# Layer-boundary rework: third split-weight slot, relocated squares and shared sum, later mean-square matmul and reordered layer-end work on ACT and DVE

A Trainium2 kernel in raw Bass, reviewed for correctness before it was run.

## The reference

~~~python
import jax, jax.numpy as jnp
from jax import lax
import numpy as np
D_MODEL = 1024
BATCH = 1
SEQ = 512
DEPTH = 2
CHUNK = 64
HEAD_DIM = 64
ROPE_THETA = 10000.0
RMS_EPS = 1e-6
A_Q_HEADS = 8
A_KV_HEADS = 2
A_WINDOW = 128
A_WINDOW_CHUNKS = A_WINDOW // CHUNK
B_HEADS = 4
B_LEFT_CHUNKS = 8
REL_CLIP = 128
C_HEADS = 4
C_BLOCK = 128
D_FF = 2816
CONV_WIDTH = 3
A_Q = A_Q_HEADS * HEAD_DIM
A_KV = A_KV_HEADS * HEAD_DIM
B_HD = B_HEADS * HEAD_DIM
C_HD = C_HEADS * HEAD_DIM
IN_SPLITS = [A_Q, A_KV, A_KV, B_HD, B_HD, B_HD, C_HD, C_HD, C_HD, C_HEADS]
N_IN = sum(IN_SPLITS)
N_BRANCH = 3
kernel_name = "hybrid_gated_swa_chunkrel_fox_convglu"
def rmsnorm(x, g):
    xf = x.astype(jnp.float32)
    y = xf * lax.rsqrt(jnp.mean(xf * xf, axis=-1, keepdims=True) + RMS_EPS)
    return (y * g.astype(jnp.float32)).astype(x.dtype)
def rope(t, pos):
    d = t.shape[-1]
    inv = ROPE_THETA ** (-jnp.arange(0, d, 2, dtype=jnp.float32) / d)
    ang = pos[:, None] * inv[None, :]
    cos, sin = jnp.cos(ang)[:, None, :], jnp.sin(ang)[:, None, :]
    tf = t.astype(jnp.float32)
    t1, t2 = tf[..., : d // 2], tf[..., d // 2:]
    return jnp.concatenate([t1 * cos - t2 * sin, t2 * cos + t1 * sin], axis=-1).astype(t.dtype)
def chunk_band(t, n_prev):
    b, s, h, d = t.shape
    nc = s // CHUNK
    tc = t.reshape(b, nc, CHUNK, h, d)
    tp = jnp.pad(tc, ((0, 0), (n_prev, 0), (0, 0), (0, 0), (0, 0)))
    return jnp.concatenate([tp[:, j:j + nc] for j in range(n_prev + 1)], axis=2)
def band_valid(nc, n_prev):
    c = jnp.arange(nc)[:, None]
    kk = jnp.arange((n_prev + 1) * CHUNK)[None, :]
    return (c - n_prev + kk // CHUNK) >= 0
def swa_sink_attention(q, k, v, sinks):
    b, s, hq, d = q.shape
    nc = s // CHUNK
    g = hq // A_KV_HEADS
    n_prev = A_WINDOW_CHUNKS - 1
    qc = q.reshape(b, nc, CHUNK, A_KV_HEADS, g, d)
    kb, vb = chunk_band(k, n_prev), chunk_band(v, n_prev)
    logits = jnp.einsum('bnqhgd,bnkhd->bnhgqk', qc, kb).astype(jnp.float32) * (d ** -0.5)
    valid = band_valid(nc, n_prev)
    logits = jnp.where(valid[None, :, None, None, None, :], logits, -jnp.inf)
    sink = jnp.broadcast_to(sinks.astype(jnp.float32).reshape(1, 1, A_KV_HEADS, g, 1, 1),
                            logits.shape[:-1] + (1,))
    probs = jax.nn.softmax(jnp.concatenate([logits, sink], axis=-1), axis=-1)[..., :-1]
    out = jnp.einsum('bnhgqk,bnkhd->bnqhgd', probs.astype(v.dtype), vb)
    return out.reshape(b, s, hq * d)
def chunk_relpos_attention(q, k, v, rel_table):
    b, s, h, d = q.shape
    nc = s // CHUNK
    n_prev = B_LEFT_CHUNKS
    kw = (n_prev + 1) * CHUNK
    qc = q.reshape(b, nc, CHUNK, h, d)
    kb, vb = chunk_band(k, n_prev), chunk_band(v, n_prev)
    logits = jnp.einsum('bnqhd,bnkhd->bnhqk', qc, kb).astype(jnp.float32) * (d ** -0.5)
    rel = jnp.arange(CHUNK)[:, None] + n_prev * CHUNK - jnp.arange(kw)[None, :]
    idx = jnp.clip(rel, -REL_CLIP, REL_CLIP) + REL_CLIP
    bias = rel_table.astype(jnp.float32)[:, idx]
    logits = logits + bias[None, None]
    valid = band_valid(nc, n_prev)
    logits = jnp.where(valid[None, :, None, None, :], logits, -jnp.inf)
    probs = jax.nn.softmax(logits, axis=-1)
    out = jnp.einsum('bnhqk,bnkhd->bnqhd', probs.astype(v.dtype), vb)
    return out.reshape(b, s, h * d)
def forgetting_attention(q, k, v, log_f):
    b, s, h, d = q.shape
    nb = s // C_BLOCK
    F = jnp.cumsum(log_f, axis=1)
    Fk = F.transpose(0, 2, 1)
    qb = q.reshape(b, nb, C_BLOCK, h, d).transpose(1, 0, 2, 3, 4)
    Fqb = F.reshape(b, nb, C_BLOCK, h).transpose(1, 0, 3, 2)
    starts = jnp.arange(nb) * C_BLOCK
    key_pos = jnp.arange(s)
    def block(args):
        q_blk, Fq, t0 = args
        logits = jnp.einsum('bqhd,bshd->bhqs', q_blk, k).astype(jnp.float32) * (d ** -0.5)
        logits = logits + Fq[..., None] - Fk[:, :, None, :]
        qpos = t0 + jnp.arange(C_BLOCK)
        logits = jnp.where(key_pos[None, :] <= qpos[:, None], logits, -jnp.inf)
        p = jax.nn.softmax(logits, axis=-1)
        return jnp.einsum('bhqs,bshd->bqhd', p.astype(v.dtype), v)
    out = lax.map(block, (qb, Fqb, starts))
    return out.transpose(1, 0, 2, 3, 4).reshape(b, s, h * d)
def hybrid_mixer(xn, w_in, b_f, sinks, rel_table, w_gate, b_gate, w_br_a, w_br_b, w_br_c, w_out):
    b, s, _ = xn.shape
    u = xn @ w_in
    offs = [int(o) for o in np.cumsum(IN_SPLITS)[:-1]]
    qa, ka, va, qb, kb, vb, qc, kc, vc, fc = jnp.split(u, offs, axis=-1)
    pos = jnp.arange(s, dtype=jnp.float32)
    hd = HEAD_DIM
    qa = rope(qa.reshape(b, s, A_Q_HEADS, hd), pos)
    ka = rope(ka.reshape(b, s, A_KV_HEADS, hd), pos)
    ya = swa_sink_attention(qa, ka, va.reshape(b, s, A_KV_HEADS, hd), sinks)
    yb = chunk_relpos_attention(qb.reshape(b, s, B_HEADS, hd), kb.reshape(b, s, B_HEADS, hd),
                                vb.reshape(b, s, B_HEADS, hd), rel_table)
    log_f = jax.nn.log_sigmoid((fc + b_f).astype(jnp.float32))
    yc = forgetting_attention(qc.reshape(b, s, C_HEADS, hd), kc.reshape(b, s, C_HEADS, hd),
                              vc.reshape(b, s, C_HEADS, hd), log_f)
    gates = jax.nn.sigmoid(xn @ w_gate + b_gate).reshape(b, s, N_BRANCH, D_MODEL)
    merged = (gates[:, :, 0] * (ya @ w_br_a) + gates[:, :, 1] * (yb @ w_br_b)
              + gates[:, :, 2] * (yc @ w_br_c))
    return merged @ w_out
def conv_glu_ffn(xn, w_up, conv_w, conv_b, w_down):
    h = xn @ w_up
    s = h.shape[1]
    hp = jnp.pad(h, ((0, 0), (CONV_WIDTH - 1, 0), (0, 0)))
    hc = conv_b
    for j in range(CONV_WIDTH):
        hc = hc + hp[:, j:j + s] * conv_w[j]
    gate, up = jnp.split(hc, 2, axis=-1)
    return (jax.nn.silu(gate) * up) @ w_down
def setup_inputs(seed: int = 0) -> dict:
    key = jax.random.key(seed)
    ks = jax.random.split(key, 20)
    f32 = jnp.float32
    def nrm(k, shape, scale):
        return jax.random.normal(k, shape, f32) * scale
    L = DEPTH
    return {
        "x": nrm(ks[0], (BATCH, SEQ, D_MODEL), 1.0),
        "norm1_g": 1.0 + nrm(ks[1], (L, D_MODEL), 0.02),
        "w_in": nrm(ks[2], (L, D_MODEL, N_IN), D_MODEL ** -0.5),
        "b_f": 3.0 + nrm(ks[3], (L, C_HEADS), 0.5),
        "sinks": nrm(ks[4], (L, A_Q_HEADS), 0.5),
        "rel_bias": nrm(ks[5], (L, B_HEADS, 2 * REL_CLIP + 1), 0.1),
        "w_gate": nrm(ks[6], (L, D_MODEL, N_BRANCH * D_MODEL), D_MODEL ** -0.5),
        "b_gate": nrm(ks[7], (L, N_BRANCH * D_MODEL), 0.02),
        "w_br_a": nrm(ks[8], (L, A_Q, D_MODEL), A_Q ** -0.5),
        "w_br_b": nrm(ks[9], (L, B_HD, D_MODEL), B_HD ** -0.5),
        "w_br_c": nrm(ks[10], (L, C_HD, D_MODEL), C_HD ** -0.5),
        "w_out": nrm(ks[11], (L, D_MODEL, D_MODEL), D_MODEL ** -0.5),
        "norm2_g": 1.0 + nrm(ks[12], (L, D_MODEL), 0.02),
        "w_up": nrm(ks[13], (L, D_MODEL, 2 * D_FF), D_MODEL ** -0.5),
        "conv_w": nrm(ks[14], (L, CONV_WIDTH, 2 * D_FF), CONV_WIDTH ** -0.5),
        "conv_b": nrm(ks[15], (L, 2 * D_FF), 0.02),
        "w_down": nrm(ks[16], (L, D_FF, D_MODEL), D_FF ** -0.5),
        "final_g": 1.0 + nrm(ks[17], (D_MODEL,), 0.02),
    }
def reference(x, norm1_g, w_in, b_f, sinks, rel_bias, w_gate, b_gate, w_br_a, w_br_b, w_br_c,
              w_out, norm2_g, w_up, conv_w, conv_b, w_down, final_g):
    h = x
    for l in range(DEPTH):
        h = h + hybrid_mixer(rmsnorm(h, norm1_g[l]), w_in[l], b_f[l], sinks[l], rel_bias[l],
                             w_gate[l], b_gate[l], w_br_a[l], w_br_b[l], w_br_c[l], w_out[l])
        h = h + conv_glu_ffn(rmsnorm(h, norm2_g[l]), w_up[l], conv_w[l], conv_b[l], w_down[l])
    return rmsnorm(h, final_g)
_drawn_inputs = setup_inputs
def setup_inputs(seed=0):
    import zlib
    import numpy as np
    out = dict(_drawn_inputs(seed))
    spreads = {}
    factors = {'norm1_g': 5.404,
     'sinks': 8.0,
     'rel_bias': 6.722,
     'b_gate': 8.0,
     'norm2_g': 2.786,
     'final_g': 2.873}
    for name, (base, spread) in spreads.items():
        noise = np.random.default_rng([zlib.crc32(name.encode()), seed]).standard_normal(out[name].shape)
        drawn = base * np.exp(spread * noise) if base else spread * noise
        out[name] = __import__('jax').numpy.asarray(drawn.astype(out[name].dtype))
    for name, factor in factors.items():
        out[name] = (out[name] * factor).astype(out[name].dtype)
    return out
~~~

## The kernel before

This version passed the check below.

Parts that the change does not touch are left out, as marked.

~~~python
from contextlib import ExitStack
import concourse.bass as bass
import numpy as np
from concourse import mybir
F32 = mybir.dt.float32
F32R = mybir.dt.float32r
ACT = mybir.ActivationFunctionType
ALU = mybir.AluOpType
P = 128
L = 2
S = 512
D = 1024
C = D // P
T = S // P
HD = 64
Q_SCALE = HD ** -0.5
EPS = 1e-6
A_PAIRS, B_PAIRS, C_PAIRS = 4, 2, 2
PAIRS = A_PAIRS + B_PAIRS + C_PAIRS
REL_CLIP = 128
D_FF = 2816
FF = D_FF // P
ACT2 = 12
KP = FF // 2
STAGE_UNIT = 55
RING = KP + 5
FIRST_PASS, SECOND_PASS = ("p1", "p5", "p6", "p4"), ("p7", "p2", "p3")
FIRST_ENDS = ("p1", "p6", "p5", "p4")
NEG = -1e30
LOWEST = -3e38
WARM = 19
RAW = 4
SPL = 2
SLOT = 8 * P
WIN = [("win", i) for i in range(10)] + [("vg", j) for j in range(C // 2)] + [("win", i) for i in range(10, 14)]
GATES = [u for b in range(3) for p in range(C // 2)
         for u in (("gate", b, 2 * p), ("gate", b, 2 * p + 1), ("proj", b, p))]
WOUT = [("wout", m) for m in range(C)]
MIX = WIN + GATES + WOUT
NMIX = len(MIX)
NUP = 2 * FF
UNITS = NMIX + NUP
PROJ_K = (A_PAIRS, B_PAIRS, C_PAIRS)
PROJ_K0 = (0, A_PAIRS, A_PAIRS + B_PAIRS)
Q_WIN = {0: 0, 1: 1, 2: 2, 3: 3, 6: 4, 7: 5, 10: 6, 11: 7}
K_WIN = {4: 0, 8: 1, 9: 2, 12: 3, 13: 4}
V_WIN = {5: 0}
ROPE = [0, 1, 2, 3, 4]
V_AT = {7: 0}
RT_COLS_AT = 8
AUG_AT = 15
F_ROW = (64, 0, 96, 32)
REL_AT = 14
F_AT = (3, 2)
MEAN_AT = (1, 0)
CHUNK = 64
CHUNKS = S // CHUNK
A_STEPS = [(g, c) for g in range(A_PAIRS // 2) for c in range(CHUNKS)]
NA = len(A_STEPS)
STEPS = A_STEPS + [(p, t, s) for p in range(A_PAIRS, PAIRS) for t in range(T) for s in range(2)]
NSTEP = len(STEPS)
GROUPS = NSTEP // 8
TURN, PV = 3, 4
NPROB = TURN + 1
SPLIT_QK = [[("qa", 0, 0, 0), ("qa", 1, 0, 0), ("ka", 0, 0, 0), ("ka", 0, 1, 0)], [("qa", 2, 0, 0), ("qa", 3, 0, 0)]]
SPLIT_QK += [[("q", p, s, s) for s in range(2)] + [("k", p - 3, s, to) for s in range(2) for to in (s, 1 - s)]
             for p in range(A_PAIRS, PAIRS)]
QK_AT = [sum(len(x) for x in SPLIT_QK[:p]) for p in range(GROUPS + 1)]
QK_UNIT = 6
BURSTS = [4 * b + 3 for b in range(NA // 4)] + [NA + 8 * b + 7 for b in range(B_PAIRS + C_PAIRS)]
# ... lines 71 to 94 left out
AHEAD, INSIDE, GMIX = groups_of_mixer()
NBANK = 4
# ... lines 97 to 99 left out
LAST_W = {"p1": 0, "p5": S, "p6": 2 * S, "p4": 3 * S, "p2": 0, "p3": S, "p7": 2 * S}
LAST_X = {"p1": 0, "p6": H2, "p5": 2 * H2, "p4": 3 * H2, "p2": 0, "p7": H2, "p3": 2 * H2}
SPLITS_1 = ("w01", "x01", "x2", "w23", "x3")
SPLITS_2 = ("w2", "x01", "w01", "x2")
NEEDS = {"p1": "x01", "p5": "x2", "p6": "w23", "p4": "x3", "p7": "x01", "p2": "w01", "p3": "x2"}
# ... lines 105 to 122 left out
FOLDS = [(x, t) for x in ("u", "v") for t in range(2)]
LATE_FOLDS = [[], [("v22", t) for t in range(2)]]
END_FOLDS = [(x, t) for t in range(2) for x in ("c21", "c22")]
FOLD_AT = [{x: i + 1 for i, x in enumerate(FOLDS + late + END_FOLDS)} for late in LATE_FOLDS]
COPIES = [(x, t) for x in ("w", "u", "v", "c21") for t in range(2)]
COPY_AT = {x: i + 1 for i, x in enumerate(COPIES)}
TILE_AT = {(x, t): 2 * i + t + 1 for i, x in enumerate(("p7", "p2", "p3")) for t in range(2)}
NSPLIT = split_at(2 * KP - 1, "x2")
NPRODUCT = product_at(2 * KP - 3, "p3")
LAST_ORDER = (2, 3, 0, 1)
OUT_ORDER = ((2, 1, 1), (2, 0, 1), (3, 1, 2), (0, 1, 3), (3, 0, 2), (1, 1, 4))
# ... lines 134 to 150 left out
CONST_AT, CONST_COLS = {}, 0
# ... lines 152 to 155 left out
def rotary_table():
    inv = np.float32(10000.0) ** (-np.arange(0, HD, 2, dtype=np.float32) / np.float32(HD))
    ang = np.arange(S, dtype=np.float32)[None, :] * inv.astype(np.float32)[:, None]
    rows = np.tile(ang, (P // (HD // 2), 1)).astype(np.float64)
# ... lines 160 to 171 left out
TURNED = max(turned_at(i) + width(i) for i in range(NSTEP))
def unit_cols(u):
    return PROJ_K[u[1]] * 2 * P if u[0] == "proj" else SLOT
def raw_slot(n):
    return n % RAW if n < NMIX else (n - NMIX) % RAW
RAW_PER_LAYER = [sum(1 for n in range(UNITS) if raw_slot(n) == s) for s in range(RAW)]
RAW_AT_FFN = [sum(1 for n in range(NMIX) if raw_slot(n) == s) for s in range(RAW)]
# ... lines 179 to 183 left out
def build(nc, A):
    with ExitStack() as ctx:
        def sb(name, shape, dt=F32):
            return ctx.enter_context(nc.sbuf_tensor(name, shape, dt))
        def under(name, shape, dt):
            with nc.sbuf_tensor(name, shape, dt) as t:
                return t
        def ps(name):
            return ctx.enter_context(nc.psum_tensor(name, [P, S], F32))
        def sem(name):
            return ctx.enter_context(nc.semaphore(name))
# ... lines 195 to 241 left out
        sums = sb("sums", [P, 8])
        sink_e = sb("sink_e", [P, 8])
        rsum = sb("rsum", [P, 8])
        nsink = sb("nsink", [P, 4])
        hi_f = hg[:, 0].bitcast(F32)
        x_in = q[:, :, :].rearrange("p c s -> p (c s)").rearrange("p (t d) -> p t d", t=T)
        out_st = x_in
        sq = [probT[:, i, 0:S] for i in range(2)]
        ssum = prob[2]
        f_lin, f_aux, f_min, f_cum = prob[0], prob[1], prob[2], probT[:, 0, 0:S]
        y_sum = [[prob[t][:, :] for t in range(T)], [rel[:, t, :] for t in range(T)]]
        y_left = [y_sum[0][t] for t in range(T)]
        y_right = [y_sum[1][t] for t in range(T)]
        y_gained = [out_st[:, t, 0:S] for t in range(T)]
        gain_row, junk = tab[:, :, :].rearrange("p i s -> p (i s)"), tmp[0][:, :]
        rot, vt = tmp, tmp[1]
        q_st = [act2[:, p] for p in range(PAIRS)]
        f_part = [act2[0:4, PAIRS - 1, i, :] for i in range(2)]
        acc = [q[:, m, :] for m in range(6)] + [k[:, 0, :], v[:, 0].rearrange("p t d -> p (t d)")]
        MERGED_AT = [0, 1, 2, 3, 4, 5, 8, 9]
# ... lines 262 to 273 left out
        HP = S + 2
# ... lines 275 to 486 left out
        def _(sp):
# ... lines 488 to 516 left out
            def load_next_first(l):
                sp.wait_ge(last_l, split_no(l, 2 * KP - 3, "w01"))
                sp.dma_start(raw[:, 0, :], A["w_in"][l + 1, 0]).then_inc(raw_in[0], 16)
            def load_up(l, f, s, chunk):
                back = RAW if not isinstance(f, int) or f >= 2 else 2
                wait_alone(sp, "sp", w_lo.sem, w_lo.at(l, NMIX + f - back))
                sp.dma_start(raw[:, s, :], A["w_up"][l, dsl(chunk, 1)].rearrange("u p n -> p (u n)")).then_inc(raw_in[s], 16)
            def load_up_pair(l, j, jj):
                f = 2 * j
# ... lines 526 to 549 left out
            def load_down(l):
                for q_ in range(2 * KP):
                    if q_ < 2:
                        sp.wait_ge(w_lo.sem, w_lo.at(l, NMIX + NUP - 3 + 2 * q_))
                    elif q_ == 2:
                        sp.wait_ge(used.sem, used.at(l, NMIX + NUP - 1))
# ... lines 556 to 599 left out
        @block.tensor
        def _(pe):
            mm = nc.tensor.matmul
            pe.sem_inc(used.sem, used.head)
            pe.sem_inc(turned.sem, turned.head)
            pe.sem_inc(pv.sem, pv.head)
            pe.sem_inc(scores.sem, scores.head)
            pe.sem_inc(v_turn.sem, v_turn.head)
            def split_mm(out, col, s, xhi, xlo, start, stop, m=P):
                a, b = whi[:, s, col:col + m], wlo[:, s, col:col + m]
                mm(out, a, xhi, start=start, stop=False)
                mm(out, a, xlo, start=False, stop=False)
                return mm(out, b, xhi, start=False, stop=stop)
            def first_mm(out, col, s, xhi, xlo, start, stop, i):
                a, b = whi[:, s, col:col + P], wlo[:, s, col:col + P]
                mm(out, a, xhi, start=start, stop=False)
                mm(out, b, xhi, start=False, stop=False)
                pe.wait_ge(hg_lo.sem, hg_lo.at(0, i - C))
                return mm(out, a, xlo, start=False, stop=stop)
            def token_mm(out, col, s, xhi, xlo, start, stop):
                a, b = whi[:, s, col:col + S], wlo[:, s, col:col + S]
                mm(out, xhi, a, start=start, stop=False)
                mm(out, xhi, b, start=False, stop=False)
                return mm(out, xlo, a, start=False, stop=stop)
            def bank_free(l, g):
                if g < NBANK:
                    pe.wait_ge(h_new.sem, h_new.at(l, g - NBANK))
                else:
                    sig, e = freed[g - NBANK]
                    pe.wait_ge(sig.sem, sig.at(l, e))
            def mean_squares(l, e):
                if (l, e) == (0, 0):
                    pe.wait_ge(ssum_done.sem, ssum_done.at(l, e * C - 1))
                    mm(bank_t[:, :], mean, ssum[:, :], start=True, stop=True).then_inc(ms.sem, 1)
                    return
                pe.wait_ge(ssum_lo.sem, ssum_lo.at(l, e))
# ... lines 636 to 750 left out
                if u[0] in ("win", "gate"):
                    return [(0, c * P, hg[:, 0, c, :], hg[:, 1, c, :], c == 0, c == C - 1) for c in range(C)]
                if u[0] == "wout":
                    return [(0, c * P, act2[:, MERGED_AT[c], 0, :], act2[:, MERGED_AT[c], 1, :], c == 0, c == C - 1)
                            for c in range(C)]
                n, c0 = PROJ_K[u[1]], PROJ_K0[u[1]]
                return [(i, c * 2 * P + i * P, act2[:, c0 + c, 0, :], act2[:, c0 + c, 1, :], c == 0, c == n - 1)
                        for i in range(2) for c in range(n)]
            def mixer_unit(l, n):
                u, s = MIX[n], n % SPL
                tiles = mixer_tiles(u)
                steps = N_STEPS[n]
                if (l, n) == (0, 1):
                    pe.wait_ge(second_lo, 1)
                elif l > 0 or n > 0:
                    pe.wait_ge(w_lo.sem, w_lo.at(l, n))
                else:
                    pe.wait_ge(half_lo, 1)
                done = 0
                for i, (gi, col, xhi, xlo, start, stop) in enumerate(tiles):
# ... lines 771 to 776 left out
                    if l == 0 and n < 2 and i == C // 2:
                        pe.wait_ge(w_lo.sem, w_lo.at(l, n))
                    if u[0] == "proj" and i == 0:
                        pe.wait_ge(y_lo.sem, y_lo.at(l, PROJ_K0[u[1]] + PROJ_K[u[1]] - 1))
                    if u == ("wout", 0):
                        pe.wait_ge(m_lo.sem, m_lo.at(l, i))
                    if (l, n) == (0, 0):
                        last = first_mm(bank[INSIDE[n][gi] % 4][:, :], col, s, xhi, xlo, start, stop, i)
                    elif u[0] == "vg":
                        last = token_mm(bank[INSIDE[n][gi] % 4][:, :], col, s, xhi, xlo, start, stop)
                    else:
                        last = split_mm(bank[INSIDE[n][gi] % 4][:, :], col, s, xhi, xlo, start, stop)
                    if (l, n, i) == (0, 2, C // 2):
                        pe.wait_ge(const_in, 16)
                        mean_squares(l, 0)
                    if i == len(tiles) - 1:
                        last.then_inc(used.sem, 1)
                    elif stop:
                        last.then_inc(v_mm.sem if u[0] == "vg" else group.sem, 1)
                    while done < steps and (i + 1) * (steps + 1) >= (done + 1) * len(tiles) and i < len(tiles) - 1:
                        attention_step(l, STEP0[n] + done)
                        done += 1
# ... lines 799 to 809 left out
            def up_pair(l, j, jj, first):
                f = 2 * j
                for i in range(2):
                    pe.wait_ge(w_lo.sem, w_lo.at(l, NMIX + f + i))
                    if not isinstance(j, int) or j >= 2:
                        before = (hp, 2 * j + i - NBANK)
# ... lines 816 to 847 left out
            def down(l):
# ... lines 849 to 854 left out
                for q_ in range(2 * KP - 2):
                    for x in order_of(q_):
# ... lines 857 to 862 left out
                        for t in range(2):
# ... lines 864 to 869 left out
                            if q_ == KP - 1 and t == 0:
                                last.then_inc(tile_a, 1)
                        last.then_inc(last_p, 1)
                ends = (2 * KP - 2, 2 * KP - 1)
                for x in SECOND_PASS:
# ... lines 875 to 882 left out
            def first_units(l):
                for m in range(6):
                    turn_back(l - 1, m)
                for n in range(2):
                    pe.wait_ge(w_lo.sem, w_lo.at(l, n))
                for c in range(C - 2):
                    for n in range(2):
# ... lines 890 to 893 left out
                    for c in range(C - 2, C):
                        last = chunk_mm(l, n, c)
                    last.then_inc(used.sem, 1)
            pe.wait_ge(wf_zero, 2)
            for _ in range(WARM):
                mm(bank_t[0:32, 0:2 * P], blank[:, 0:32], blank[:, :], start=True, stop=True)
            for l in range(L):
                if l > 0:
                    first_units(l)
                    mean_squares(l, 0)
                for n in range(0 if l == 0 else 2, NMIX):
                    ahead(l, n)
                    mixer_unit(l, n)
                for j in range(2):
                    up_pair(l, j, j, j == 0)
                    if (l, j) == (L - 1, 1):
                        pe.wait_ge(rms.sem, rms.at(l, 1))
                        pe.wait_ge(fin_diff, 1)
                        turn_residual(bank_s, 4, 2).then_inc(fin_tr, 1)
# ... lines 913 to 917 left out
        def _(act):
# ... lines 919 to 921 left out
            def split_hi(l, n, s, r, arrived, cols):
                act.wait_ge(raw_in[r], arrived)
                act.wait_ge(used.sem, used.at(l, n - SPL))
                fn(whi[:, s, 0:cols], raw[:, r, 0:cols], ACT.Copy).then_inc(w_hi.sem, 1)
            def split_hi_mixer(l, n):
                split_hi(l, n, n % SPL, raw_slot(n), raw_value(l, n), unit_cols(MIX[n]))
            def split_hi_ffn(l, f, r, cols):
                split_hi(l, NMIX + f, r % SPL, r, raw_value_ffn(l, f, r), cols)
            def gained_hi(m, row, ready):
                act.wait_ge(h_new.sem, ready)
                fn(hg[:, 0, m, :], h[:, m, :], ACT.Copy, scale=gain(row, m)).then_inc(hg_hi.sem, 1)
            def square(m, ready, free_sq):
                act.wait_ge(h_new.sem, ready)
                if free_sq is not None:
                    act.wait_ge(ssum_done.sem, free_sq)
                fn(sq[m % 2][:, :], h[:, m, :], ACT.Square).then_inc(sq_done.sem, 1)
            def norm_chunk(l, e, m):
                row, ready = 2 * l + 1 + e, h_new.at(l, e * C + m)
                free_sq = ssum_done.at(l, e * C + m - 2) if m >= 2 else None
                if m < C - 1:
                    gained_hi(m, row, ready)
                square(m, ready, free_sq)
                if m == C - 1:
                    gained_hi(m, row, ready)
            def sum_hi(l, e):
                act.wait_ge(ssum_done.sem, ssum_done.at(l, e * C - 1))
                fn(ssum_r[:, 0, :], ssum[:, :], ACT.Copy).then_inc(ssum_hi.sem, 1)
            def root(l, e):
                act.wait_ge(ms.sem, ms.at(l, e))
                fn(rt[:, :], bank_t[:, :], ACT.Sqrt, bias=eps).then_inc(rms.sem, 1)
            def load_x(c):
# ... lines 953 to 957 left out
            def first_hi(c):
                act.wait_ge(x_in_s[c], 16)
                fn(hg[:, 0, c, :], h[:, c, :], ACT.Copy, scale=gain(0, c)).then_inc(hg_hi.sem, 1)
            def first_square(c):
                if c >= 2:
                    act.wait_ge(ssum_done.sem, c - 1)
                to = ssum if c == 0 else sq[c % 2]
                fn(to[:, :], h[:, c, :], ACT.Square).then_inc(sq_done.sem, 1)
            act.wait_ge(half_in, 16)
            fn(whi[:, 0, 0:SLOT // 2], first[:, 0:SLOT // 2], ACT.Copy).then_inc(half_hi, 1)
            for c in range(C):
                first_hi(c)
                if c == 3:
                    act.wait_ge(raw_in[0], 16)
                    fn(whi[:, 0, SLOT // 2:SLOT], raw[:, 0, SLOT // 2:SLOT], ACT.Copy).then_inc(w_hi.sem, 1)
            act.dma_start(conv[:, :], A["conv"]).then_inc(late_in, 16)
            def forget_abs(l):
# ... lines 975 to 983 left out
            def forget_hi(l):
                act.wait_ge(f_sum.sem, f_sum.at(l, 0))
                fn(f_part[0], f_cum[0:4, :], ACT.Copy).then_inc(f_hi.sem, 1)
            def split_qk_hi(l, item):
                kind, c, s, to = item
# ... lines 989 to 991 left out
                if kind == "qa":
                    fn(qa_rows(c, 0), q[:, c, :].rearrange("p (c n) -> p c n", n=CHUNK), ACT.Copy).then_inc(qk_hi.sem, 1)
                elif kind == "ka":
                    fn(ka_st[:, s, 0, :], k[:, 0, :], ACT.Copy, scale=own_half[:, s:s + 1]).then_inc(qk_hi.sem, 1)
                elif kind == "q":
                    if c >= A_PAIRS + B_PAIRS:
                        fn(fq[r, 2 * (c - A_PAIRS - B_PAIRS) + s, :], q[r, c, :], ACT.Copy)
                    fn(q_st[c][r, s, :], q[r, c, :], ACT.Copy).then_inc(qk_hi.sem, 1)
                else:
                    fn(k_st(c, s)[to * HD:(to + 1) * HD, 0, :], k[r, c, :], ACT.Copy).then_inc(qk_hi.sem, 1)
            def step_exp_a(l, i):
                _, c = STEPS[i]
# ... lines 1004 to 1019 left out
            def step_copy(l, i):
                w, at = width(i), turned_at(i)
                act.wait_ge(turned.sem, turned.at(l, i))
                if i < NA:
                    if i % 4 == 0:
                        act.wait_ge(pv.sem, pv.at(l, max(-1, i // 4 - 2)))
                    fn(probT[:, :, at:at + P], pair(bank_t[:, 0:w]), ACT.Copy).then_inc(p_t.sem, 1)
                    return
                if i % 8 == 0:
                    act.wait_ge(pv.sem, pv.at(l, A_PAIRS + (i - NA) // 8 - 1))
                fn(probT[:, i % 2, at:at + w], bank_t[:, 0:w], ACT.Copy).then_inc(p_t.sem, 1)
            def branch_hi(l, p):
                act.wait_ge(pv.sem, pv.at(l, p))
# ... lines 1033 to 1075 left out
            def conv_tap2(l, i, jj, pair):
                act.wait_ge(hp.sem, hp.at(l, 2 * pair + i))
                act.wait_ge(glu.sem, glu.at(l, pair - 2))
                fn(cv[i][jj], hpad[i][jj][:, 2:HP], ACT.Identity, scale=cpar(l, i * FF + pair, 2),
                   bias=cpar(l, i * FF + pair, 3)).then_inc(tap2.sem, 1)
            def up_pair(l, j, jj, before, store=None):
                f = 2 * j
                if not (isinstance(j, int) and j == 0):
# ... lines 1084 to 1095 left out
            def residual_in():
                act.wait_ge(fin_tr, 1)
                for t in range(2):
                    fn(y_sum[1][2 + t], bank_s[t][:, :], ACT.Copy).then_inc(fin_res, 1)
            def last_hi(l, q_, what):
                if slot_of(q_) > 1 and last_before(q_, slot_of) is None:
                    act.wait_ge(last_l, split_no(l, KP + (8 if slot_of(q_) == 3 else 4), "x2"))
                elif q_ >= 2:
                    before = last_before(q_, slot_of)
                    x = {"w01": "p5", "x01": "p6", "x2": "p5", "w23": "p4", "x3": "p4"}[what] if q_ < KP else order_of(before)[-1]
                    act.wait_ge(last_p, product_no(l, before, x))
                elif what[0] == "w":
                    act.wait_ge(used.sem, used.at(l, NMIX + NUP - (2 if (q_, what) == (0, "w01") else 1)))
# ... lines 1109 to 1118 left out
                if (q_, what) == (0, "x01"):
                    act.wait_ge(staged_out, 16 * KP * (l + 1))
                fn(last_to(q_, what, 0), last_from(q_, what), ACT.Copy).then_inc(last_h, 1)
            def load_staged(l, p):
                wait_alone(act, "act", staged_out, 16 * (p + l * KP))
# ... lines 1124 to 1127 left out
            def copy_out(l, x):
                to, source = {"w": (w_sum, "p1"), "u": (u_sum, "p6"), "v": (v_sum, "p5"), "c21": (c21_of[l], "p4")}[x]
                for t in range(2):
                    if x == "u":
                        act.wait_ge(fold, fold_no(l, "u", t))
                    elif t == 0:
                        act.wait_ge(tile_a, tile_a_no(l, source))
                    else:
                        act.wait_ge(last_p, product_no(l, KP - 1, source))
                    fn(to[t], bank_of[source][t][:, :], ACT.Copy).then_inc(copied, 1)
            def down(l):
                for q_ in range(2 * KP):
# ... lines 1140 to 1145 left out
                    if q_ == 2:
                        gated(l, FF - 1, 1)
                        fn(stat[:, 1, 0:1], eps, ACT.Sqrt)
                    if q_ == KP:
                        for x in ("u", "v", "c21"):
                            copy_out(l, x)
            def end_out(l, x, t):
                act.wait_ge(tile_b, tile_no(l, x, t))
                fn(y_back[x == "p3"][t], bank_of[x][t][:, :], ACT.Copy).then_inc(ends_out, 1)
            def layer_end(l):
                end_out(l, "p2", 0)
                for n in range(2):
                    if n == 0:
                        act.wait_ge(last_p, product_no(l, 2 * KP - 4, "p3"))
                    split_hi_mixer(l + 1, n)
                    end_out(l, ("p2", "p3")[n], 1 - n)
                end_out(l, "p3", 1)
                for m in range(C):
                    norm_chunk(l, 1, m)
            for l in range(L):
                for n in range(NMIX):
                    if n + 1 == NMIX:
                        split_hi_ffn(l, 0, 0, SLOT)
                    elif (l, n) == (0, 0):
                        act.wait_ge(second_in, 16)
                        fn(whi[:, 1, 0:SLOT // 2], raw[:, 1, 0:SLOT // 2], ACT.Copy).then_inc(second_hi, 1)
                        act.wait_ge(raw_in[1], 16)
                        fn(whi[:, 1, SLOT // 2:SLOT], raw[:, 1, SLOT // 2:SLOT], ACT.Copy).then_inc(w_hi.sem, 1)
                    elif (n > 1 if l > 0 else n not in (1, 2)):
                        split_hi_mixer(l, n + 1)
                    if l == 0 and n == 0:
                        for c in range(C):
                            first_square(c)
                            if c == 3:
                                split_hi_mixer(l, 2)
                        act.wait_ge(const_in, 16)
                        fn(stat[:, 1, 0:1], eps, ACT.Sqrt)
                    if n == MEAN_AT[l]:
                        act.wait_ge(const_in, 16)
                        if l == 0:
                            split_hi_mixer(l, n + 2)
                        else:
                            sum_hi(l, 0)
                            split_hi_mixer(l, 2)
                        root(l, 0)
                        if l == 0:
                            after(l, 0)
                    if n > 0 and (l, n) != (0, 1):
                        after(l, n - 1)
                    if n == F_AT[l] + 1:
                        forget_abs(l)
                        forget_exp(l)
                    if n == F_AT[l] + 2:
# ... lines 1199 to 1215 left out
                up_pair(l, 1, 1, True)
                act.wait_ge(ssum_done.sem, ssum_done.at(l, C - 1))
                load_staged(l, 1)
                up_pair(l, 2, 0, True)
# ... lines 1220 to 1229 left out
            def square_left(i, t):
# ... lines 1231 to 1234 left out
                else:
                    act.wait_ge(tile_b, tile_no(L - 1, "p2", t))
                fn(junk, y_left[t], ACT.Square, accum_out=mx[:, t:t + 1]).then_inc(fin_left, 1)
            def square_right(i, t):
                if t > 1:
                    act.wait_ge(fold, fold_no(L - 1, "c22", t - 2))
                else:
                    act.wait_ge(tile_b, tile_no(L - 1, "p3", t))
                if i > 0:
                    act.wait_ge(fin_sq, i)
                fn(junk_r, y_right[t], ACT.Square, accum_out=nmx[:, t:t + 1]).then_inc(fin_sq, 1)
            def root_of(i, t):
                act.wait_ge(fin_bias, i + 1)
# ... lines 1248 to 1263 left out
            for i, t in enumerate((1, 0)):
                act.wait_ge(fin_rec, T)
                fn(out_st[:, t, 0:S], y_gained[t], ACT.Copy, scale=stat[:, 1, t:t + 1]).then_inc(o_fin_a, 1)
                act.wait_ge(o_fin_a, i + 1)
                act.dma_start(A["out"][0, t * P:(t + 1) * P, 0:S], out_st[:, t, 0:S]).then_inc(stored, 16)
        @block.vector
        def _(dve):
# ... lines 1271 to 1566 left out
            def last_lo(l, q_, what):
                dve.wait_ge(last_h, split_no(l, q_, what))
                ve.tensor_tensor(last_to(q_, what, 1), last_from(q_, what), last_to(q_, what, 0).bitcast(F32),
                                 ALU.subtract).then_inc(last_l, 1)
            def weight_sums(l, p, at):
                b11, t1, t2, t4, t3 = [at[:, i * S:(i + 1) * S] for i in range(5)]
                wait_alone(dve, "dve", staged_in, 16 * (p + l * KP) + 16)
                ve.tensor_tensor(t3, t2, t1, ALU.subtract).then_inc(w_sums, 1)
                wait_alone(dve, "dve", w_sums, 4 * (p + l * KP) + 1)
                ve.tensor_tensor(t1, t1, b11, ALU.subtract).then_inc(w_sums, 1)
                wait_alone(dve, "dve", w_sums, 4 * (p + l * KP) + 2)
                ve.tensor_tensor(t2, t2, t1, ALU.subtract).then_inc(w_sums, 1)
                wait_alone(dve, "dve", w_sums, 4 * (p + l * KP) + 3)
                ve.tensor_tensor(t4, t4, t2, ALU.subtract).then_inc(w_sums, 1)
            def activation_sums(l, p):
                wait_alone(dve, "dve", glu.sem, glu.at(l, 2 * p + 1))
                ve.tensor_tensor(s1_of(p), x_quarter(p, Q_S2), x_quarter(p, Q_A22), ALU.add).then_inc(pair_sum, 1)
                wait_alone(dve, "dve", pair_sum, 2 * (p + l * KP) + 1)
                ve.tensor_tensor(x_quarter(p, Q_S2), s1_of(p), x_quarter(p, Q_A11), ALU.subtract).then_inc(pair_sum, 1)
            def second_activations(l, p):
                dve.wait_ge(last_l, split_no(l, p, "x3"))
                four = x_four[:, p, :, :]
                ve.tensor_tensor(four[:, Q_A11:Q_A22 + 1:Q_A22, :], four[:, Q_A12:Q_A22 + 1, :],
                                 four[:, Q_S2:Q_S2 + 1, :].to_broadcast([P, 2, H2]), ALU.subtract).then_inc(x_sums, 1)
            def residual_difference(i):
                if i == 0:
                    wait_alone(dve, "dve", sq_done.sem, sq_done.at(L - 1, C - 1))
                wait_alone(dve, "dve", hg_hi.sem, hg_hi.at(L - 1, C - 1))
                if i > 0:
# ... lines 1596 to 1598 left out
                to = (h[:, 4:8, last_tokens], h[:, 4:8, first_tokens], h[:, 0:4, last_tokens])[i]
                ve.tensor_tensor(to, to, base, ALU.subtract).then_inc(fin_diff, 1)
            def fold_in(l, x, t):
                if x == "u":
                    if t == 0:
                        dve.wait_ge(tile_a, tile_a_no(l, "p6"))
                    else:
                        dve.wait_ge(last_p, product_no(l, KP - 1, "p6"))
                    dve.wait_ge(copied, copy_no(l, "w", t))
                    to = with_ = bank_of["p6"][t][:, :]
# ... lines 1609 to 1621 left out
                else:
                    dve.wait_ge(tile_b, tile_no(l, "p7", t))
                    to = with_ = c21_of[l][t]
                    what = bank_of["p7"][t][:, :]
                ve.tensor_tensor(to, with_, what, ALU.add).then_inc(fold, 1)
            def down(l):
                for q_ in range(2 * KP):
# ... lines 1629 to 1644 left out
                        fold_in(l, "v", 0)
                        fold_in(l, "v", 1)
                    if q_ == KP + 3:
                        for x, t in LATE_FOLDS[l]:
                            fold_in(l, x, t)
            def evac_back(l, m):
                dve.wait_ge(back, m + 1)
                ve.tensor_tensor(h[:, m, :], h[:, m, :], bank_back[m % 4][:, :], ALU.add).then_inc(h_new.sem, 1)
            def layer_end(l):
                for x, t in END_FOLDS:
                    fold_in(l, x, t)
                split_lo_mixer(l + 1, 0)
                split_lo_mixer(l + 1, 1)
                evac_back(l, 0)
                for m in range(1, C):
                    evac_back(l, m)
                    norm_lo(l, C + m - 1, m - 1, 2 * l + 2)
                norm_lo(l, 2 * C - 1, C - 1, 2 * l + 2)
            def halve_gate_bias(l):
                dve.wait_ge(small_in, 16 * l + 16)
                ve.tensor_scalar(gate_b[:, :], small[:, 0:3 * C], 0.5, None, ALU.mult).then_inc(half_b.sem, 1)
            for l in range(L):
                for n in range(NMIX):
                    if n + 1 == NMIX:
                        split_lo_ffn(l, 0, 0, SLOT)
                    elif (l, n) == (0, 0):
                        dve.wait_ge(second_hi, 1)
                        ve.tensor_tensor(wlo[:, 1, 0:SLOT // 2], raw[:, 1, 0:SLOT // 2],
                                         whi[:, 1, 0:SLOT // 2].bitcast(F32), ALU.subtract).then_inc(second_lo, 1)
                        dve.wait_ge(w_hi.sem, w_hi.at(0, 1))
                        ve.tensor_tensor(wlo[:, 1, SLOT // 2:SLOT], raw[:, 1, SLOT // 2:SLOT],
                                         whi[:, 1, SLOT // 2:SLOT].bitcast(F32), ALU.subtract).then_inc(w_lo.sem, 1)
                    elif (n > 1 if l > 0 else n not in (1, 2, 3)):
                        split_lo_mixer(l, n + 1)
                    if l == 0 and n == 0:
                        for c in range(1, C):
                            dve.wait_ge(sq_done.sem, c + 1)
                            dve.wait_ge(ssum_done.sem, c)
                            ve.tensor_tensor(ssum[:, :], ssum[:, :], sq[c % 2][:, :], ALU.add).then_inc(ssum_done.sem, 1)
                            if c == 3:
                                split_lo_mixer(l, 2)
                    if n == 1 - l:
                        dve.wait_ge(wf_in, 16 * l + 16)
                        row = gains[:, 2 * l * C:2 * l * C + C]
                        ve.tensor_tensor(wf_g[:, :, :], wf[:, :, :], row.unsqueeze(2).to_broadcast([P, C, 4]),
                                         ALU.mult).then_inc(wf_s.sem, 1)
                    if l == 0 and n == 1:
                        dve.wait_ge(const_in, 16)
                        split_lo_mixer(l, n + 2)
                    if n == MEAN_AT[l]:
                        if l > 0:
                            sum_lo(l, 0)
                            split_lo_mixer(l, 2)
                        reciprocal_rms(l, 0)
                    if l == 0 and n == 1:
                        scale_tables(l)
                    if n == 0:
                        continue
                    if l > 0 and n == 1:
                        scale_tables(l)
                    if l > 0 and n == F_AT[l] + 3:
                        forget_sum(l)
# ... lines 1707 to 1756 left out
            def bias_of(i, t):
                dve.wait_ge(fin_left, i + 1)
                ve.tensor_scalar(sums[:, t:t + 1], mx[:, t:t + 1], 1.0 / D, eps, ALU.mult, ALU.add).then_inc(fin_bias, 1)
            def reciprocal_of(i, t):
                dve.wait_ge(fin_root, i + 1)
# ... lines 1762 to 1781 left out
            bias_of(3, 1)
            gain_left(3, 1)
            final_out(1, 3)
            reciprocal_of(2, 0)
            final_out(2, 0)
            reciprocal_of(3, 1)
            final_out(3, 1)
        @block.gpsimd
        def _(pool):
            def add_square(m, ready, own):
                if m == 0:
                    wait_alone(pool, "pool", sq_done.sem, ready)
                    nc.gpsimd.tensor_copy(ssum[:, :], sq[0][:, :]).then_inc(ssum_done.sem, 1)
                else:
                    pool.wait_ge(sq_done.sem, ready)
                    pool.wait_ge(ssum_done.sem, own)
                    nc.gpsimd.tensor_tensor(ssum[:, :], ssum[:, :], sq[m % 2][:, :], ALU.add).then_inc(ssum_done.sem, 1)
            zeros = k[:, 4, 0:2 * P]
            nc.gpsimd.memset(zeros, 0.0).then_inc(wf_zero, 1)
            pool.wait_ge(wf_zero, 1)
            nc.gpsimd.tensor_copy(blank[:, :], zeros).then_inc(wf_zero, 1)
            for l in range(L):
                for e in range(2):
                    if (l, e) == (L - 1, 1):
                        continue
                    for m in range(C):
                        add_square(m, sq_done.at(l, e * C + m), ssum_done.at(l, e * C + m - 1))
            pool.wait_ge(gain_row_in, 16)
            for i, t in enumerate(LAST_ORDER[0:2]):
                pool.wait_ge(fold, fold_no(L - 1, "c21", t - 2))
                nc.gpsimd.tensor_tensor(y_gained[t], y_left[t], gain_row[:, 0:S], ALU.mult).then_inc(fin_yp, 1)
                pool.wait_ge(fin_yp, i + 1)
                pool.wait_ge(fin_rec, i + 1)
                nc.gpsimd.tensor_scalar(out_st[:, t, 0:S], y_gained[t], stat[:, 1, t:t + 1], None,
                                        ALU.mult).then_inc(o_fin_p, 1)
def kernel(**inputs):
# ... lines 1818 to 1859 left out
    for name, x in arrays.items():
        arrays[name] = np.ascontiguousarray(x)
        aps[name] = nc.dram_tensor(f"in_{name}", x.shape, F32, kind="ExternalInput").ap()
    aps["w_sums"] = nc.dram_tensor("w_sums", (L, KP, P, 4 * S), F32, kind="Internal").ap()
    aps["out"] = nc.dram_tensor("out_0", (1, S, D), F32, kind="ExternalOutput").ap()
# ... lines 1865 to 1868 left out
~~~

## The change

The change shortens the handover from layer 0 to layer 1. Units 0, 1 and 2 of the next layer's `w_in` are split before the last output tiles are evacuated, with unit 2 held in two spare `act2` chunks, so TensorE can run straight on into unit 2 and take the mean-square matmul in its middle. The end-of-layer squares get one `q` chunk each, so ScalarE no longer waits for a free square buffer, and the sum of squares is shared between GpSimd and VectorE. The later unit splits and the forget-gate work of layer 1 are moved to match.

~~~diff
--- before.py
+++ after.py
@@ -50,10 +50,11 @@
 RT_COLS_AT = 8
 AUG_AT = 15
 F_ROW = (64, 0, 96, 32)
 REL_AT = 14
-F_AT = (3, 2)
+F_AT = (3, 3)
 MEAN_AT = (1, 0)
+NEXT_SPLIT = {0: (), 1: (4,), 2: (), 3: (5,), 4: ()}
 CHUNK = 64
 CHUNKS = S // CHUNK
 A_STEPS = [(g, c) for g in range(A_PAIRS // 2) for c in range(CHUNKS)]
 NA = len(A_STEPS)
@@ -247,8 +248,11 @@
         x_in = q[:, :, :].rearrange("p c s -> p (c s)").rearrange("p (t d) -> p t d", t=T)
         out_st = x_in
         sq = [probT[:, i, 0:S] for i in range(2)]
         ssum = prob[2]
+        def sq_of(l, e, m):
+            return q[:, m, :] if (l, e) == (0, 1) else sq[m % 2][:, :]
+        third = [act2[:, j].rearrange("p i n -> p (i n)") for j in (ACT2 - 1, ACT2 - 2)]
         f_lin, f_aux, f_min, f_cum = prob[0], prob[1], prob[2], probT[:, 0, 0:S]
         y_sum = [[prob[t][:, :] for t in range(T)], [rel[:, t, :] for t in range(T)]]
         y_left = [y_sum[0][t] for t in range(T)]
         y_right = [y_sum[1][t] for t in range(T)]
@@ -605,9 +609,10 @@
             pe.sem_inc(pv.sem, pv.head)
             pe.sem_inc(scores.sem, scores.head)
             pe.sem_inc(v_turn.sem, v_turn.head)
             def split_mm(out, col, s, xhi, xlo, start, stop, m=P):
-                a, b = whi[:, s, col:col + m], wlo[:, s, col:col + m]
+                hi, lo = third if s == SPL else (whi[:, s, :], wlo[:, s, :])
+                a, b = hi[:, col:col + m], lo[:, col:col + m]
                 mm(out, a, xhi, start=start, stop=False)
                 mm(out, a, xlo, start=False, stop=False)
                 return mm(out, b, xhi, start=False, stop=stop)
             def first_mm(out, col, s, xhi, xlo, start, stop, i):
@@ -756,9 +761,9 @@
                 n, c0 = PROJ_K[u[1]], PROJ_K0[u[1]]
                 return [(i, c * 2 * P + i * P, act2[:, c0 + c, 0, :], act2[:, c0 + c, 1, :], c == 0, c == n - 1)
                         for i in range(2) for c in range(n)]
             def mixer_unit(l, n):
-                u, s = MIX[n], n % SPL
+                u, s = MIX[n], SPL if l > 0 and n == 2 else n % SPL
                 tiles = mixer_tiles(u)
                 steps = N_STEPS[n]
                 if (l, n) == (0, 1):
                     pe.wait_ge(second_lo, 1)
@@ -785,9 +790,9 @@
                     elif u[0] == "vg":
                         last = token_mm(bank[INSIDE[n][gi] % 4][:, :], col, s, xhi, xlo, start, stop)
                     else:
                         last = split_mm(bank[INSIDE[n][gi] % 4][:, :], col, s, xhi, xlo, start, stop)
-                    if (l, n, i) == (0, 2, C // 2):
+                    if (n, i) == (2, C // 2):
                         pe.wait_ge(const_in, 16)
                         mean_squares(l, 0)
                     if i == len(tiles) - 1:
                         last.then_inc(used.sem, 1)
@@ -899,9 +904,8 @@
                 mm(bank_t[0:32, 0:2 * P], blank[:, 0:32], blank[:, :], start=True, stop=True)
             for l in range(L):
                 if l > 0:
                     first_units(l)
-                    mean_squares(l, 0)
                 for n in range(0 if l == 0 else 2, NMIX):
                     ahead(l, n)
                     mixer_unit(l, n)
                 for j in range(2):
@@ -929,19 +933,19 @@
                 split_hi(l, NMIX + f, r % SPL, r, raw_value_ffn(l, f, r), cols)
             def gained_hi(m, row, ready):
                 act.wait_ge(h_new.sem, ready)
                 fn(hg[:, 0, m, :], h[:, m, :], ACT.Copy, scale=gain(row, m)).then_inc(hg_hi.sem, 1)
-            def square(m, ready, free_sq):
+            def square(l, e, m, ready, free_sq):
                 act.wait_ge(h_new.sem, ready)
                 if free_sq is not None:
                     act.wait_ge(ssum_done.sem, free_sq)
-                fn(sq[m % 2][:, :], h[:, m, :], ACT.Square).then_inc(sq_done.sem, 1)
+                fn(sq_of(l, e, m), h[:, m, :], ACT.Square).then_inc(sq_done.sem, 1)
             def norm_chunk(l, e, m):
                 row, ready = 2 * l + 1 + e, h_new.at(l, e * C + m)
-                free_sq = ssum_done.at(l, e * C + m - 2) if m >= 2 else None
+                free_sq = ssum_done.at(l, e * C + m - 2) if m >= 2 and (l, e) != (0, 1) else None
                 if m < C - 1:
                     gained_hi(m, row, ready)
-                square(m, ready, free_sq)
+                square(l, e, m, ready, free_sq)
                 if m == C - 1:
                     gained_hi(m, row, ready)
             def sum_hi(l, e):
                 act.wait_ge(ssum_done.sem, ssum_done.at(l, e * C - 1))
@@ -1151,16 +1155,19 @@
                             copy_out(l, x)
             def end_out(l, x, t):
                 act.wait_ge(tile_b, tile_no(l, x, t))
                 fn(y_back[x == "p3"][t], bank_of[x][t][:, :], ACT.Copy).then_inc(ends_out, 1)
+            def split_hi_third(l):
+                act.wait_ge(raw_in[raw_slot(2)], raw_value(l, 2))
+                fn(third[0], raw[:, raw_slot(2), :], ACT.Copy).then_inc(w_hi.sem, 1)
             def layer_end(l):
-                end_out(l, "p2", 0)
-                for n in range(2):
-                    if n == 0:
-                        act.wait_ge(last_p, product_no(l, 2 * KP - 4, "p3"))
-                    split_hi_mixer(l + 1, n)
-                    end_out(l, ("p2", "p3")[n], 1 - n)
-                end_out(l, "p3", 1)
+                act.wait_ge(last_p, product_no(l, 2 * KP - 4, "p3"))
+                split_hi_mixer(l + 1, 0)
+                split_hi_mixer(l + 1, 1)
+                split_hi_third(l + 1)
+                for x in ("p2", "p3"):
+                    for t in range(2):
+                        end_out(l, x, t)
                 for m in range(C):
                     norm_chunk(l, 1, m)
             for l in range(L):
                 for n in range(NMIX):
@@ -1170,9 +1177,12 @@
                         act.wait_ge(second_in, 16)
                         fn(whi[:, 1, 0:SLOT // 2], raw[:, 1, 0:SLOT // 2], ACT.Copy).then_inc(second_hi, 1)
                         act.wait_ge(raw_in[1], 16)
                         fn(whi[:, 1, SLOT // 2:SLOT], raw[:, 1, SLOT // 2:SLOT], ACT.Copy).then_inc(w_hi.sem, 1)
-                    elif (n > 1 if l > 0 else n not in (1, 2)):
+                    elif l > 0 and n in NEXT_SPLIT:
+                        for n_ in NEXT_SPLIT[n]:
+                            split_hi_mixer(l, n_)
+                    elif l > 0 or n not in (1, 2):
                         split_hi_mixer(l, n + 1)
                     if l == 0 and n == 0:
                         for c in range(C):
                             first_square(c)
@@ -1185,9 +1195,9 @@
                         if l == 0:
                             split_hi_mixer(l, n + 2)
                         else:
                             sum_hi(l, 0)
-                            split_hi_mixer(l, 2)
+                            split_hi_mixer(l, 3)
                         root(l, 0)
                         if l == 0:
                             after(l, 0)
                     if n > 0 and (l, n) != (0, 1):
@@ -1650,17 +1660,23 @@
             def evac_back(l, m):
                 dve.wait_ge(back, m + 1)
                 ve.tensor_tensor(h[:, m, :], h[:, m, :], bank_back[m % 4][:, :], ALU.add).then_inc(h_new.sem, 1)
             def layer_end(l):
+                split_lo_mixer(l + 1, 0)
+                split_lo_mixer(l + 1, 1)
                 for x, t in END_FOLDS:
                     fold_in(l, x, t)
-                split_lo_mixer(l + 1, 0)
-                split_lo_mixer(l + 1, 1)
+                dve.wait_ge(w_hi.sem, w_hi.at(l + 1, 2))
+                ve.tensor_tensor(third[1], raw[:, raw_slot(2), :], third[0].bitcast(F32), ALU.subtract).then_inc(w_lo.sem, 1)
                 evac_back(l, 0)
                 for m in range(1, C):
                     evac_back(l, m)
                     norm_lo(l, C + m - 1, m - 1, 2 * l + 2)
                 norm_lo(l, 2 * C - 1, C - 1, 2 * l + 2)
+                for m in range(C // 2, C):
+                    dve.wait_ge(sq_done.sem, sq_done.at(l, C + m))
+                    dve.wait_ge(ssum_done.sem, ssum_done.at(l, C + m - 1))
+                    ve.tensor_tensor(ssum[:, :], ssum[:, :], sq_of(l, 1, m), ALU.add).then_inc(ssum_done.sem, 1)
             def halve_gate_bias(l):
                 dve.wait_ge(small_in, 16 * l + 16)
                 ve.tensor_scalar(gate_b[:, :], small[:, 0:3 * C], 0.5, None, ALU.mult).then_inc(half_b.sem, 1)
             for l in range(L):
@@ -1673,9 +1689,12 @@
                                          whi[:, 1, 0:SLOT // 2].bitcast(F32), ALU.subtract).then_inc(second_lo, 1)
                         dve.wait_ge(w_hi.sem, w_hi.at(0, 1))
                         ve.tensor_tensor(wlo[:, 1, SLOT // 2:SLOT], raw[:, 1, SLOT // 2:SLOT],
                                          whi[:, 1, SLOT // 2:SLOT].bitcast(F32), ALU.subtract).then_inc(w_lo.sem, 1)
-                    elif (n > 1 if l > 0 else n not in (1, 2, 3)):
+                    elif l > 0 and n in NEXT_SPLIT:
+                        for n_ in NEXT_SPLIT[n]:
+                            split_lo_mixer(l, n_)
+                    elif l > 0 or n not in (1, 2, 3):
                         split_lo_mixer(l, n + 1)
                     if l == 0 and n == 0:
                         for c in range(1, C):
                             dve.wait_ge(sq_done.sem, c + 1)
@@ -1693,9 +1712,9 @@
                         split_lo_mixer(l, n + 2)
                     if n == MEAN_AT[l]:
                         if l > 0:
                             sum_lo(l, 0)
-                            split_lo_mixer(l, 2)
+                            split_lo_mixer(l, 3)
                         reciprocal_rms(l, 0)
                     if l == 0 and n == 1:
                         scale_tables(l)
                     if n == 0:
@@ -1787,26 +1806,26 @@
             reciprocal_of(3, 1)
             final_out(3, 1)
         @block.gpsimd
         def _(pool):
-            def add_square(m, ready, own):
+            def add_square(m, source, ready, own):
                 if m == 0:
                     wait_alone(pool, "pool", sq_done.sem, ready)
-                    nc.gpsimd.tensor_copy(ssum[:, :], sq[0][:, :]).then_inc(ssum_done.sem, 1)
+                    nc.gpsimd.tensor_copy(ssum[:, :], source).then_inc(ssum_done.sem, 1)
                 else:
                     pool.wait_ge(sq_done.sem, ready)
                     pool.wait_ge(ssum_done.sem, own)
-                    nc.gpsimd.tensor_tensor(ssum[:, :], ssum[:, :], sq[m % 2][:, :], ALU.add).then_inc(ssum_done.sem, 1)
+                    nc.gpsimd.tensor_tensor(ssum[:, :], ssum[:, :], source, ALU.add).then_inc(ssum_done.sem, 1)
             zeros = k[:, 4, 0:2 * P]
             nc.gpsimd.memset(zeros, 0.0).then_inc(wf_zero, 1)
             pool.wait_ge(wf_zero, 1)
             nc.gpsimd.tensor_copy(blank[:, :], zeros).then_inc(wf_zero, 1)
             for l in range(L):
                 for e in range(2):
                     if (l, e) == (L - 1, 1):
                         continue
-                    for m in range(C):
-                        add_square(m, sq_done.at(l, e * C + m), ssum_done.at(l, e * C + m - 1))
+                    for m in range(C // 2 if e == 1 else C):
+                        add_square(m, sq_of(l, e, m), sq_done.at(l, e * C + m), ssum_done.at(l, e * C + m - 1))
             pool.wait_ge(gain_row_in, 16)
             for i, t in enumerate(LAST_ORDER[0:2]):
                 pool.wait_ge(fold, fold_no(L - 1, "c21", t - 2))
                 nc.gpsimd.tensor_tensor(y_gained[t], y_left[t], gain_row[:, 0:S], ALU.mult).then_inc(fin_yp, 1)
~~~

## The check

The check is the build for the chip, then a run in the instruction-level simulator with its race detector on. The run must end, and the outputs must be finite and agree with the reference within bounds. The ways it can end:

A. it passes
B. a data race: two accesses to the same memory (SBUF, PSUM or DRAM) that nothing orders, a PSUM bank conflict among them
C. a semaphore race: a wait that different increments can meet, or an increment or clear that is not ordered with a wait and can change what the wait sees
D. deadlock or hang: instructions wait on each other for ever, whether the build finds the cycle, the simulator stops, or the run times out
E. NaN or inf turns up in an output or on the way
F. wrong values: finite, but they differ from the reference by more than the check allows
G. a read of memory that was never written or still holds another tile's data, or an access out of bounds
H. the build refuses the kernel: no space, an operand or instruction that the hardware rules do not allow, or a check of the builder such as low-precision accumulation
I. the chip stops the program with an error

## The review, before the run

**Third weight slot (`act2[:, 11]` hi, `act2[:, 10]` lo).** This is the riskiest part.
- Shape is right: `[P, 2, S]` flattens to 1024 = `SLOT` columns.
- `act2` already feeds matmuls, so the dtype fits, and the subtract uses `third[0].bitcast(F32)`.
- With `KP` = 11 pairs of four 256-column quarters, `x_four` looks like `act2[0..10]`. Late slots 2 and 3 need 2 × 4608 columns, which would be `act2[0..8]`; that matches the waits on `KP + 4` and `KP + 8`.
- On that reading chunk 11 is idle late in `down`. Chunk 10 is last read by the splits of q_ = 21.
- ScalarE's read of chunk 10 precedes `last_h`. VectorE's own reads precede the PE products it waits for through `tile_b` in `END_FOLDS`. The lo write comes after both.
- PE reads the slot in unit 2. The next writers of that area should be the K splits, which follow unit 8's `qkv` increment.
- The definitions of `c21_of[0]`, `u_sum`, `y_back` and `s1_of` are not shown. One of them still in use in chunk 11 would be a race.

**Unit order and counts in layer 1.**
- `layer_end` splits 0, 1, 2. The loop then splits 3 at n=0 (`MEAN_AT`), 4 at n=1, 5 at n=3 and 6 at n=5, then n+1.
- Each unit is split once and in order, on ScalarE and VectorE alike, so `w_hi.at` and `w_lo.at` still name the right increment.
- `used.at(l, n - SPL)`: unit 3 waits for unit 1, the real last user of slot 1. Unit 4 waits for unit 2, stricter than its need (unit 0). Unit 5 waits for unit 3.
- `raw[2]` is reloaded only after `w_lo` of unit 2, which follows both reads.

**Deadlock.**
- PE unit 2 waits for `w_lo.at(1, 2)`, raised before any `evac_back`.
- In its middle it waits for `ssum_lo`. That needs ACT `sum_hi` and DVE `sum_lo`, both ahead of anything waiting for `ms`.
- ACT `split_hi_mixer(1, 3)` needs only `used(1, 1)`. `root` then gets `ms` from unit 2. Unit 4's split waits for `used(1, 2)`, which does not need `after(1, 0)`.
- Units 0 to 3 take four banks, so their bank waits do not need the later rms.
- Unit 2's load must not wait for `ends_out` or `back`, because ACT now asks for it before `end_out`. Unit 3's load must not wait for the root. Those SP lines are hidden; the visible one, `load_next_first`, waits only for `last_l`.

**Squares in `q`.**
- ScalarE writes `q[:, m, :]` only after `h_new.at(0, C + m)`, so after `turn_back(m)` and every down product.
- The next writes of `q` in layer 1 are evacuations after `root` or `scale_tables`, behind all eight additions. Dropping `free_sq` is therefore justified.
- It would fail only if `y_back` or a c21/c22 tile still to be turned lies in `q`.

**`ssum` and `ssum_done`.**
- Pool does m = 0..3 and DVE does m = 4..7: eight increments, as before.
- DVE's first add waits for `ssum_done.at(l, C + 3)`, Pool's last. Each later add waits for the one before, so the increments form one chain and no wait can be met by a wrong one.
- Pool's next write of `ssum`, at (1, 0), follows `sq_done` from ScalarE, which has already passed `sum_hi`.

**Mean squares.** The (2, C // 2) test fires once per layer. Removing the call after `first_units` leaves one `ms` increment for (1, 0). `bank_t` is separate from unit 2's accumulating bank.

**`F_AT` = (3, 3).** Layer 1's gate work moves to layer 0's position, after the root has read `bank_t`. `forget_sum` lands at n=6, after `after(1, 5)`. Its scratch (`prob[0..2]`, `probT[:, 0]`) should still be ahead of attention, since layer 0 runs on the same schedule.

**Numerics.** The hi/lo products and the order of the eight additions are unchanged.

Least trust: the early ScalarE write of `third[0]` while PE still finishes `down`, because the aliases are hidden.

A 64%, B 14%, C 3%, D 8%, E 2%, F 5%, G 2%, H 1%, I 1%.

Forecast: A

## The result

The version failed with a data race.

~~~text
RaceCondition: Single-core race (core 0)
WRITE(act2) without proper synchronization with prior op READ(act2_f) which is DVE instruction #906, but this WRITE is only synchronized with DVE instructions through #905.
Prior Instruction I-10810 : DVE TensorTensor wait:S[last_h]>=99 out=[dt.float32r@act2_set+4352:[[12288, 128], [1, 256]]] in=[dt.float32@act2_f_set+10240:[[12288, 128], [1, 256]], dt.float32@act2_set+3584:[[12288, 128], [1, 256]]] op=AluOpType.subtract  update:S[last_l]++1
Current Instruction I-10822 : DVE TensorTensor wait:S[w_hi]>=109 out=[dt.float32r@act2_set+10240:[[12288, 128], [1, 1024]]] in=[dt.float32@raw_set+2048:[[4096, 128], [1, 1024]], dt.float32@act2_set+11264:[[12288, 128], [1, 1024]]] op=AluOpType.subtract  update:S[w_lo]++1
~~~

## The repair

A later version passed the same check. Against the failing version:

~~~diff
--- before.py
+++ after.py
@@ -1659,18 +1659,19 @@
                             fold_in(l, x, t)
             def evac_back(l, m):
                 dve.wait_ge(back, m + 1)
                 ve.tensor_tensor(h[:, m, :], h[:, m, :], bank_back[m % 4][:, :], ALU.add).then_inc(h_new.sem, 1)
             def layer_end(l):
                 split_lo_mixer(l + 1, 0)
                 split_lo_mixer(l + 1, 1)
                 for x, t in END_FOLDS:
                     fold_in(l, x, t)
+                wait_alone(dve, "dve", last_l, split_no(l, 2 * KP - 1, "x2"))
                 dve.wait_ge(w_hi.sem, w_hi.at(l + 1, 2))
                 ve.tensor_tensor(third[1], raw[:, raw_slot(2), :], third[0].bitcast(F32), ALU.subtract).then_inc(w_lo.sem, 1)
                 evac_back(l, 0)
                 for m in range(1, C):
                     evac_back(l, m)
                     norm_lo(l, C + m - 1, m - 1, 2 * l + 2)
                 norm_lo(l, 2 * C - 1, C - 1, 2 * l + 2)
                 for m in range(C // 2, C):
                     dve.wait_ge(sq_done.sem, sq_done.at(l, C + m))
~~~

## Why

**The two accesses.** The current instruction I-10822 is the new line `ve.tensor_tensor(third[1], raw[:, raw_slot(2), :], third[0].bitcast(F32), ALU.subtract)`.
- Its output starts at 10240 = 10 × 1024, which is `act2[:, ACT2 - 2]`. Its inputs start at 2048 (raw slot 2) and at 11264 = 11 × 1024, which is `third[0]`.
- Its wait, `S[w_hi]>=109`, identifies the trip. `NMIX` is 18 + 36 + 8 = 62 and `NUP` is 44, so `UNITS` is 106, and layer 1's unit 2 is increment 106 + 3 = 109. This is `layer_end(0)`.

The prior instruction I-10810 is the subtract in `last_lo`: it waits on `last_h` and raises `last_l`.
- It reads 256 columns of `act2_f` from 10240, so it overlaps the first quarter of the 1024 columns being written. The two names alias one memory.
- Its value 99 is the layer's last split: `SPLITS_1` has five entries for 11 trips, `SPLITS_2` four for 11 more, and 55 + 44 = 99. The last entry of `SPLITS_2` is `"x2"`, so this is `split_no(0, 2 * KP - 1, "x2")`.

**What is missing.** The write must follow the read on the same engine, VectorE. The detector does not accept program order for that; it wants a semaphore that shows the read complete.
- Between the two, VectorE issues `split_lo_mixer(l + 1, 0)`, `split_lo_mixer(l + 1, 1)` and the folds of `END_FOLDS`. No wait among those and the final `w_hi` wait carries completion of #906. The message says the known point is #905, one instruction short.
- The printed fold branch waits for `tile_no(l, "p7", t)`. By `NEEDS`, p7 needs only `"x01"`. The product of the second pass that needs `"x2"` is `"p3"`, the last in `SECOND_PASS`. ScalarE waits for p3's tiles in `end_out`, but the changed `layer_end` puts `split_hi_third` ahead of every `end_out`, so `w_hi` does not carry that order either.
- `evac_back` and its `back` wait come only after the write.

Before the change, these splits wrote only `whi` and `wlo`. Chunk 10 became a destination of such a split only with `third`.

**The repair.** It is the one line `wait_alone(dve, "dve", last_l, split_no(l, 2 * KP - 1, "x2"))`, placed before the write.
- `last_l` is raised on completion by the very subtract the message names, so the wait covers #906 and the earlier splits.
- The increment comes from an earlier VectorE instruction, so the wait cannot block for ever.
- This is a real ordering edge from reader to writer, so it cures what the detector reported rather than hiding it.
- Nothing else changed, and the repaired version passed. The other uses of `third`, the shared sum, the squares in `q` and the moved mean-square matmul therefore needed no change to pass this check.

**Not settled.** The evidence does not show which semaphore chain brought VectorE's knowledge to #905. Part of `fold_in` and the loads of raw slot 2 are among the lines left out. Whether the failing version would have given right values without the detector was not run.

## On a chip

Probably only the checker objects: the two splits and the folds stand between the read and the write in VectorE's strict FIFO, and the Trainium skill's page "VectorE: DVE Perf Modes" reports that one intervening VectorE instruction removed the stale reads it measured. That measurement is of read-after-write, not of this write-after-read, and no chip run is shown, so harm is unlikely but not excluded.

## The review in hindsight

The review looked at the right buffer and the right reader, then closed the suspicion with this step: "VectorE's own reads precede the PE products it waits for through `tile_b` in `END_FOLDS`." It assumed that the tile waited for depends on every split.

Printed lines say otherwise. The visible fold waits for `tile_no(l, "p7", t)`, `NEEDS` ties p7 to `"x01"`, `SPLITS_2` puts `"x2"` after `"x01"` and `"w01"`, and in `SECOND_PASS` only p3 needs `"x2"`. The hidden c22 branch could in principle have waited for more, but that was not raised as an open point.

The next sentence, "The lo write comes after both", holds for ScalarE's read through `last_h`; for VectorE's own read it gives issue order and names no completion wait. The review also placed its least trust in ScalarE's write of `third[0]` and in hidden aliases, while the reported write was VectorE's `third[1]`, whose overlap with the last split's source the review had itself worked out. B was given 14%.

## What to carry to other kernels

When a change reuses a buffer early as scratch, list its last readers on every engine, the writing engine included, and for each name the semaphore value that proves that read complete. A wait on a downstream product need not cover a piece that product does not use; check which of several ordered pieces it depends on, because the last piece may feed a later product. In this run the detector did not take VectorE's program order as ordering a write after an earlier read, even with other instructions between, and a wait on the reader's own completion semaphore satisfied it.
